# A change to a kernel

A Trainium2 kernel in raw Bass. Each change is traced through the code before it is run; then its result is given, and at the end why.

## The inputs

From the reference program:

~~~python
D_MODEL = 1024
BATCH = 1
SEQ = 1024
DEPTH = 1
HEAD_DIM = 64
N_HEADS_NSA = 8
N_KV_NSA = 2
GROUP = N_HEADS_NSA // N_KV_NSA
N_HEADS_FOX = 8
D_NSA = N_HEADS_NSA * HEAD_DIM
D_KV_NSA = N_KV_NSA * HEAD_DIM
D_FOX = N_HEADS_FOX * HEAD_DIM
CMP_BLOCK = 32
CMP_STRIDE = 16
CMP_RATIO = CMP_BLOCK // CMP_STRIDE
CMP_HIDDEN = 128
SLC_BLOCK = 64
TOP_N = 16
WINDOW = 512
NSA_Q_BLOCK = 64
Q_BLOCK = 128
ROPE_THETA = 500000.0
ROPE_DIM = HEAD_DIM // 4
D_FF = 2816
N_MOD = 9
RMS_EPS = 1e-6
NEG_INF = -1e30
FORCE_SCORE = 1e4
IN_SIZES = (D_NSA, D_KV_NSA, D_KV_NSA, D_KV_NSA, D_KV_NSA, D_KV_NSA, D_KV_NSA,
            3 * N_HEADS_NSA, D_FOX, D_FOX, D_FOX, N_HEADS_FOX, D_MODEL, D_MODEL)
D_IN = sum(IN_SIZES)
kernel_name = "macaron_nsa_fox_hybrid_adaln"
_drawn_inputs = setup_inputs
def setup_inputs(seed: int = 0) -> dict:
    key = jax.random.key(seed)
    ks = jax.random.split(key, 32)
    L, D = DEPTH, D_MODEL
    def w(k, shape, fan_in, mult=1.0):
        return jax.random.normal(k, shape, jnp.float32) * (mult * fan_in ** -0.5)
    def gain(k, shape):
        return 1.0 + 0.05 * jax.random.normal(k, shape, jnp.float32)
    return {
        'x': jax.random.normal(ks[0], (BATCH, SEQ, D), jnp.float32),
        'c': jax.random.normal(ks[1], (BATCH, D), jnp.float32),
        'positions': (jnp.arange(SEQ, dtype=jnp.int32)[None, :]
                      + jax.random.randint(ks[2], (BATCH, 1), 0, 1024, dtype=jnp.int32)),
        'w_ada': w(ks[3], (L, D, N_MOD * D), D, 0.5),
        'b_ada': 0.02 * jax.random.normal(ks[4], (L, N_MOD * D), jnp.float32),
        'g_ffn1': gain(ks[5], (L, D)),
        'w_gate1': w(ks[6], (L, D, D_FF), D),
        'w_up1': w(ks[7], (L, D, D_FF), D),
        'w_down1': w(ks[8], (L, D_FF, D), D_FF),
        'g_mix': gain(ks[9], (L, D)),
        'w_in': w(ks[10], (L, D, D_IN), D),
        'b_forget': 3.0 + 0.5 * jax.random.normal(ks[11], (L, N_HEADS_FOX), jnp.float32),
        'pe_ck': 0.5 * jax.random.normal(ks[12], (L, CMP_BLOCK, HEAD_DIM), jnp.float32),
        'w1_ck': w(ks[13], (L, CMP_BLOCK * HEAD_DIM, CMP_HIDDEN), CMP_BLOCK * HEAD_DIM),
        'w2_ck': w(ks[14], (L, CMP_HIDDEN, HEAD_DIM), CMP_HIDDEN),
        'pe_cv': 0.5 * jax.random.normal(ks[15], (L, CMP_BLOCK, HEAD_DIM), jnp.float32),
        'w1_cv': w(ks[16], (L, CMP_BLOCK * HEAD_DIM, CMP_HIDDEN), CMP_BLOCK * HEAD_DIM),
        'w2_cv': w(ks[17], (L, CMP_HIDDEN, HEAD_DIM), CMP_HIDDEN),
        'w_up_nsa': w(ks[18], (L, D_NSA, D), D_NSA),
        'w_up_fox': w(ks[19], (L, D_FOX, D), D_FOX),
        'w_o': w(ks[20], (L, D, D), D),
        'g_ffn2': gain(ks[21], (L, D)),
        'w_gate2': w(ks[22], (L, D, D_FF), D),
        'w_up2': w(ks[23], (L, D, D_FF), D),
        'w_down2': w(ks[24], (L, D_FF, D), D_FF),
        'g_final': gain(ks[25], (D,)),
    }
def setup_inputs(seed=0):
    import zlib
    import numpy as np
    out = dict(_drawn_inputs(seed))
    spreads = {}
    factors = {'b_ada': 3.886,
     'g_ffn1': 6.812,
     'g_mix': 8.0,
     'b_forget': 3.86,
     'pe_ck': 8.0,
     'w1_ck': 5.323,
     'w2_ck': 5.494,
     'g_ffn2': 7.317,
     'pe_cv': 6.234}
    for name, (base, spread) in spreads.items():
        noise = np.random.default_rng([zlib.crc32(name.encode()), seed]).standard_normal(out[name].shape)
        drawn = base * np.exp(spread * noise) if base else spread * noise
        out[name] = __import__('jax').numpy.asarray(drawn.astype(out[name].dtype))
    for name, factor in factors.items():
        out[name] = (out[name] * factor).astype(out[name].dtype)
    return out
~~~

## The kernel

This version passes the check below. Parts that the changes do not touch are left out, as marked.

~~~python
from contextlib import ExitStack
import concourse.bass as bass
from concourse import mybir
F32 = mybir.dt.float32
F32R = mybir.dt.float32r
BF16 = mybir.dt.bfloat16
I32 = mybir.dt.int32
ALU = mybir.AluOpType
ACT = mybir.ActivationFunctionType
AX = mybir.AxisListType
P = 128
D = 1024
T = 1024
NT = D // P
HALF = 512
NH = T // HALF
# ... lines 17 to 19 left out
N_MOD = 9
# ... lines 21 to 28 left out
SH1, SC1, GA1, SH2, SC2, GA2, SH3, SC3, GA3 = range(N_MOD)
def halves(h):
    return slice(h * HALF, (h + 1) * HALF)
# ... lines 32 to 63 left out
    bank, freed, owner, at = [], [], [None] * 4, 0
    for p, (u, r, k) in enumerate(A_PACKS):
        n = 1 if k * A_LEN[u][r] <= 4 else 2
        at = 0 if at + n > 4 else at
        before = [o for o in owner[at:at + n] if o is not None]
# ... lines 69 to 71 left out
        at = (at + n) % 4
    return bank, freed
def a_places():
    at, freed, live, seg, pos = [], [], [], 0, 0
    for s in range(A_ROWS):
        cols = a_len(s) * P
# ... lines 78 to 87 left out
A_PLACE, A_PLACE_FREED = a_places()
# ... lines 89 to 111 left out
GATE, UP = 0, 1
PAIRS = NF // 2
UNIT = (1, 7, 6, 2, 5, 4, 3)
PLAIN = [(0, b, 10 * r + k) for k in (1, 2) for r in (1, 2) for b in (GATE, UP)]
PRODUCTS = PLAIN + [(p, b, q) for p in range(1, PAIRS) for b in (GATE, UP) for q in UNIT]
AT = {e: g for g, e in enumerate(PRODUCTS)}
N_PROD = len(PRODUCTS)
SLOTS = [g if g < len(PLAIN) else UNIT.index(e[2]) for g, e in enumerate(PRODUCTS)]
BEFORE = [max((j for j in range(g) if SLOTS[j] == SLOTS[g]), default=None) for g in range(N_PROD)]
AHEAD = 6
PRELUDE = len(PLAIN)
# ... lines 123 to 126 left out
    at, step = {}, PRELUDE
# ... lines 128 to 146 left out
D_SUM_AT = [sum(D_SUM_OPS.get(j, 0) for j, _, _ in D_GROUPS[:g + 1]) for g in range(D_N)]
D_E = (16, 17, 26, 27, 0, 1, 2, 3, 4, 5, 6)
D_QUAD = {1: 1, 2: 3, 3: 2}
D_SUM = (7, 5, 6, 4)
# ... lines 151 to 157 stand in the diff
W_SUMS = {}
for p in range(1, PAIRS):
    for b in (GATE, UP):
        for n, early in ((3, 7), (1, 7), (2, 2 if p == 1 else 5), (4, 2)):
            if (p, b, n) not in FIRST_SUMS:
# ... lines 163 to 173 stand in the diff
def x_at_count(j):
    return 13 + j
# ... lines 176 to 200 left out
    name, at = {"M": ("ga", GA_AT), "V": ("tr", TR_AT) if j == 1 else ("ga", GA_AT), "F": ("lo", HI_OF), "R": ("rw", RW_AT)}[kind]
# ... lines 202 to 218 left out
O_SQ = [0, 1, 2, 3, 8, 9, 10, 11, 4, 5, 6, 7, 13, 15, 12, 14]
# ... lines 220 to 239 left out
def build(nc, aps, outs):
    ctx = ExitStack()
    with ctx:
        def sb(name, shape, dt=F32):
            return ctx.enter_context(nc.sbuf_tensor(name, shape, dt))
        def sem(name):
            return ctx.enter_context(nc.semaphore(name))
        KW = T
        ps = ctx.enter_context(nc.psum_tensor("ps", [P, 8, HALF], F32))
        ps_gate = ps[:, 0:2, :].rearrange("p a b -> p (a b)")
        ps_up = ps[:, 2:4, :].rearrange("p a b -> p (a b)")
        def ps_at(bank):
            return ps[:, bank, :]
# ... lines 253 to 260 left out
        f_r = nc.alloc_sbuf_tensor_at("f_r", [P, 28 * KW], F32, offset=r_at)
        def rt(at, n=1):
            tile, at = (r_main, at) if at < 28 else (r_z, at - 28)
            return tile[:, at * KW:(at + n) * KW]
        def ft(at, n=1):
            tile, at = (f_main, at) if at < 14 else (f_z, at - 14)
            return tile[:, at * KW:(at + n) * KW]
# ... lines 268 to 275 left out
        prod_hi_t = [rt(a)[:, 0:HALF] for a in slot_at]
        prod_lo_t = [rt(a)[:, HALF:T] for a in slot_at]
        pair_raw = [ft(8 + 2 * b, 2).rearrange("p (r c) -> p r c", r=2) for b in range(2)]
        quad_a = [{(i, j): pair_raw[b][:, i, halves(j)] for i in range(2) for j in range(2)} for b in range(2)]
        s3 = sb("s3", [P, HALF])
# ... lines 281 to 292 stand in the diff
        down_a = [(rt(a), rt(a + 1)) for a in (20, 24, 10)]
        down_a_raw = [ft(8), ft(9), ft(10)]
# ... lines 295 to 313 left out
        rstd_of = [ft(13), ft(16), ft(13), ft(11)]
        gains = sb("gains_sb", [P, 4, NT])
        b_ada = sb("b_ada_sb", [P, N_MOD, NT])
        mods = sb("mods", [P, N_MOD, NT])
        mods_half = sb("mods_half", [P, N_MOD, NT])
# ... lines 319 to 331 stand in the diff
        plain_raw = [ft(11), ft(11), ft(11)]
# ... lines 333 to 362 left out
        zero = sb("zero", [P, 1])
        ident_f = sb("ident_f", [P, P])
        gate_t = sb("gate_t", [P, NT, 24])
        rope_k = sb("rope_consts", [P, 2])
        pe2 = sb("pe2", [P, 2, 16])
        b_fg = sb("b_fg", [P, 1])
        w2_f = sb("w2_f", [P, 2, P])
# ... lines 370 to 403 left out
        part = ft(15)
        def scratch(name, shape, dt=F32):
            return nc.dram_tensor(name, shape, dt, kind="Internal").ap()
# ... lines 407 to 412 left out
        x_d = scratch("x_d", (NT, P, T))
        o_heads = [o_d[k].rearrange("n (e d) t -> (n e) d t", e=2) for k in range(2)]
        s_small = sem("small_in")
# ... lines 416 to 423 stand in the diff
        s_raw = sem("raw_out_up")
# ... lines 425 to 431 stand in the diff
            two = {n: [sem(f"f_{n}{k}") for k in range(2)] for n in ("row0", "raw")}
            return {**one, **two, "dg": [sem(f"f_dg{k}") for k in range(3)], "st": [sem(f"f_st{q}") for q in range(4)]}
        both = ffn_sems()
        fsem = [both, both]
# ... lines 436 to 445 left out
        fbase = [{**{n: f * (c + mix_counts.get(n, 0)) for n, c in once.items()}, "dg": [f * c for c in dg_once],
# ... lines 447 to 460 left out
        q_ = {n: sem(f"q_{n}") for n in
              ("const", "w", "rope", "pos", "sin", "own", "blk", "bh", "bl", "w2", "cmp",
               "gsg", "gtr", "gt", "frow", "fz", "fl", "cf", "cfd", "fe")}
# ... lines 464 to 485 left out
                e.wait_ge(osem["mm"], O_TILE_BEFORE[g] + 1)
# ... lines 487 to 511 left out
                e.wait_ge(nsem["sp"], SUM_P[k] + 4 * h + (0, 0, 1, 2, 0, 3)[n] + 1)
        a_of = {1: (0, 0), 2: (0, 1), 4: (1, 1), 5: (1, 0), 6: (0, 0), 3: (0, 1)}
        def source_of(g):
            p, b, q = PRODUCTS[g]
            if p == 0:
                return quad_a[b][q // 10 - 1, q % 10 - 1]
            return s3[:] if q == 7 else quad_a[b][a_of[q]]
# ... lines 519 to 536 left out
        def pair_loaded(e, f, p, b, row=1):
            s, z = fsem[f], fbase[f]
            if p == 0:
                e.wait_ge(s["row0"][b], z["row0"] + 16)
            if p > 0 or row == 1:
                e.wait_ge(s["raw"][b], z["raw"] + 16 * (p + 1))
        block = ctx.enter_context(nc.Block())
        w_pair = [(aps["wg1"], aps["wu1"]), (aps["wg2"], aps["wu2"])]
        w_even, w_odd = [aps["we1"], aps["we2"]], [aps["wo1"], aps["wo2"]]
        @block.sync
        def _(sp):
# ... lines 548 to 561 stand in the diff
                sp.dma_start(act_d[{1: 0, 3: 1, 2: 2}[q], p], act_q[q]).then_inc(s["st"][q], 16)
            def sum_stores(f, p):
                s, z = fsem[f], fbase[f]
# ... lines 565 to 583 left out
            def gate_up_loads(f, k):
# ... lines 585 to 630 left out
                if f == 0:
                    sp.dma_start(part_f.bitcast(I32), aps["pos"].partition_broadcast(P)).then_inc(q_["pos"], 16)
                sum_stores(f, last)
                down_load(f, 5)
# ... lines 635 to 641 stand in the diff
                        sp.wait_ge(s["st"][0], z["st"][0] + 64 * PAIRS)
                    sp.dma_start(x[:, n, :], aps["xT"][n] if f == 0 else x_d[n]).then_inc(s["xin"], 16)
# ... lines 644 to 662 left out
            def output(m):
# ... lines 664 to 678 stand in the diff
                sp.dma_start(pair_raw[u % 2], aps["wmix"][7 + 2 * u:9 + 2 * u].rearrange("r p c -> p r c")).then_inc(both["raw"][u % 2], 16)
# ... lines 680 to 861 left out
                output(m)
# ... lines 863 to 869 stand in the diff
            def exp_table():
                act.activation(warm[:], eps[:], ACT.Exp)
# ... lines 872 to 875 left out
                act.activation(sq_f[j % 3], x[:, X_POS[j % NT], halves(j // NT)], ACT.Square).then_inc(nsem["sq"], 1)
# ... lines 877 to 881 left out
                act.activation(sq_f[at % 3], x[:, j % NT, halves(j // NT)], ACT.Square).then_inc(nsem["sq"], 1)
            def std(k, h):
                s = nsem
                act.wait_ge(s["mm"], 2 * k + h + 1)
                act.activation(rstd_of[k][:, halves(h)], stat_of[k][h], ACT.Sqrt, bias=eps[:, 0:1],
                               scale=1.0 / D).then_inc(s["std"], 1)
# ... lines 888 to 895 stand in the diff
                               scale=nrm_a[:, k, n:n + 1]).then_inc(s["f"], 1)
            def x_high(k, q, i):
                s = nsem
                if q in (1, 2, 8, 3):
                    act.wait_ge(s["f"], 16 * k + 4 * X_ORDER.index(q) + i + 1)
                else:
                    if i == 0 and q in (4, 5):
                        act.wait_ge(both["mm"], mb["mm"] + M_PLAIN if k == 1 else fbase[k // 2]["mm"] + (4 if q == 4 else 8))
                    act.wait_ge(s["t"], x_sum_at(k, {7: 3, 6: 2, 5: 1, 4: 4}[q], i))
                act.copy(x_hi[k][q][:, i], chunk(q, i)).then_inc(s["hh"], 1)
# ... lines 906 to 912 stand in the diff
                    act.wait_ge(s["ws"], z["ws"] + W_SUM_AT[p, b, {7: 3, 5: 1, 6: 2, 3: 4}[q]])
                act.copy(prod_hi_t[SLOTS[g]], source_of(g)).then_inc(s["wh"], 1)
            def taken(f, g):
                s, z = fsem[f], fbase[f]
# ... lines 917 to 962 left out
            def plain_taken(f, i):
# ... lines 964 to 967 left out
                else:
# ... lines 969 to 975 stand in the diff
                plain_taken(f, 0)
# ... lines 977 to 998 left out
            def gate_up(f):
                for g in range(PRELUDE, N_PROD):
                    if g > PRELUDE + 2 and not late(g - 1):
                        taken(f, g - 1)
# ... lines 1003 to 1013 stand in the diff
                        for t in {2: (0,), 4: (1,), 3: (2,)}.get(q, ()):
# ... lines 1015 to 1316 left out
            def o_upper(og):
# ... lines 1318 to 1320 left out
                total, other, _ = o_part(og)
                act.copy(total, other).then_inc(asem["oa"], 1)
            def o_high(og):
                act.wait_ge(asem["oo"], og + 1)
# ... lines 1325 to 1348 stand in the diff
                plain_high(VC_T)
            down(0, 1, early_mix, mix_high)
            std(1, 1)
# ... lines 1352 to 1406 left out
            act.wait_ge(osem["mm"], O_LATE)
# ... lines 1408 to 1428 left out
        def _(pool):
# ... lines 1430 to 1445 left out
                pool.tensor_tensor(sum_p[h], sq_f[(j - 1) % 3] if n == 1 else sum_p[h], sq_f[j % 3], ALU.add).then_inc(s["sp"], 1)
# ... lines 1447 to 1452 left out
                pool.tensor_tensor(sum_p[0], sq_f[O_SQ.index(0) % 3] if j == 1 else sum_p[0], square, ALU.add).then_inc(s["sp"], 1)
# ... lines 1454 to 1469 left out
            def weight_low(f, g):
                s, z, slot = fsem[f], fbase[f], SLOTS[g]
                pool.wait_ge(s["wh"], z["wh"] + g + 1)
                pool.tensor_tensor(prod_lo_t[slot], source_of(g), prod_hi_t[slot].bitcast(F32), ALU.subtract).then_inc(s["wl"], 1)
# ... lines 1474 to 1487 left out
            def plain_low(e):
                for k in range(2):
                    pool.wait_ge(both["wh"], mb["wh"] + 2 * e + k + 1)
                    a = rt(plain_at[e][k])
                    pool.tensor_tensor(a[:, HALF:T], plain_raw[e][:, halves(k)], a[:, 0:HALF].bitcast(F32), ALU.subtract).then_inc(both["wl"], 1)
            def mix_weight_low(g):
                s = both
                pool.wait_ge(s["wh"], mb["wh"] + M_PLAIN + g + 1)
# ... lines 1496 to 1503 stand in the diff
                weight_low(0, g)
# ... lines 1505 to 1548 left out
                pool.tensor_tensor(o_w_lo[g], o_quad(*O_ORDER[g]), o_w_hi[g].bitcast(F32), ALU.subtract).then_inc(s["wl"], 1)
# ... lines 1550 to 1612 left out
        def _(dve):
# ... lines 1614 to 1635 left out
            def reciprocal(k, h):
                s = nsem
                r = rstd_of[k][:, halves(h)]
                dve.wait_ge(s["std"], 2 * k + h + 1)
                dve.reciprocal(r, r).then_inc(s["rstd"], 1)
            def shift_scale(k):
                sc = 3 * k + SC1
                dve.wait_ge(s_mods, MOD_AT[sc, 0])
                dve.scalar_tensor_tensor(nrm_a[:, k, :], mods[:, sc, :], 1.0, gains[:, k, :], ALU.add,
                                         ALU.mult).then_inc(nsem["ab"], 1)
            def x_low(k, q, i):
                s = nsem
                dve.wait_ge(s["hh"], HH[k] + x_count(q, i))
                dve.tensor_tensor(x_lo[k][q][:, i], chunk(q, i), x_hi[k][q][:, i].bitcast(F32), ALU.subtract).then_inc(s["hl"], 1)
# ... lines 1650 to 1692 left out
            def taken(f, g):
# ... lines 1694 to 1703 left out
                elif q == 5:
                    dve.tensor_tensor(p7, bank_b[b], p7, ALU.add).then_inc(s["c22"], 1)
                    if b == UP:
                        dve.wait_ge(s["c22"], z["c22"] + u + 1)
                        dve.wait_ge(s["sil"], z["sil"] + 4 * p + 2)
                        dve.tensor_tensor(act_q[3], act_q[3], p7, ALU.mult).then_inc(s["act"], 1)
                else:
                    i, n, bank = {2: (0, 1, bank_a), 4: (2, 3, bank_e), 3: (1, 4, bank_b)}[q]
                    dve.wait_ge(s["sil"], z["sil"] + 4 * p + n)
# ... lines 1713 to 1744 stand in the diff
            def plain_taken(f, i):
                s, z = fsem[f], fbase[f]
# ... lines 1747 to 1749 left out
                else:
                    dve.wait_ge(s["mm"], z["mm"] + AT[0, UP, (12, 22)[i - 2]] + 1)
                dve.wait_ge(s["sil"], z["sil"] + i + 1)
# ... lines 1753 to 1759 stand in the diff
                    t1_t3(k, i)
                weight_sum(f, 1, GATE, 3)
                weight_sum(f, 1, GATE, 1)
# ... lines 1763 to 1783 left out
            def gate_up(f):
                for g in range(PRELUDE, N_PROD):
                    if g > PRELUDE and g - 1 != AT[1, GATE, 6]:
# ... lines 1787 to 1793 stand in the diff
                        ada(p, 4 * b + UNIT.index(q))
                    if b == GATE:
                        for i in ({4: (0, 1), 3: (2, 3)} if p == 1 else {5: (0, 1), 3: (2, 3)}).get(q, ()):
# ... lines 1797 to 1812 left out
            def down_sums(f, g):
                s, z, (j, k, n), slot = fsem[f], fbase[f], D_GROUPS[g], g % 3
                e, raw, at = down_e(k, n), split2(down_w_raw[slot], n), z["ws"] + 8 * (PAIRS - 1) + D_SUM_AT[g]
# ... lines 1816 to 1830 left out
            def add_x(f, i, m, gate):
# ... lines 1832 to 1838 left out
                dve.scalar_tensor_tensor(xs, ps_at(D_BANKS[j][m]), gate[:, n:n + 1], xs, ALU.mult, ALU.add).then_inc(s["x"], 1)
            def rope_tables():
                steps = [0]
                def own(ins):
# ... lines 1843 to 1849 stand in the diff
                yield
# ... lines 1851 to 1868 left out
            def down(f, k, gate):
# ... lines 1870 to 1872 left out
                for g in range(3, D_N):
# ... lines 1874 to 1896 left out
                    if k == 1 and 36 <= g < 40:
                        for m in (2 * (g - 36), 2 * (g - 36) + 1):
                            x_low(1, (1, 2)[m // 4], m % 4)
                for m in range(4):
                    add_x(f, 6, m, gate)
# ... lines 1902 to 1926 stand in the diff
                dve.wait_ge(q_[name], n)
# ... lines 1928 to 2117 left out
                        dve.tensor_tensor(w2_lo[:], w2_f[:], w2_hi[:].bitcast(F32), ALU.subtract).then_inc(q_["w2"], 1)
# ... lines 2119 to 2248 left out
                dve.wait_ge(osem["mm"], O_AT[u, 5] + 1)
# ... lines 2250 to 2305 left out
            dve.wait_ge(nsem["rstd"], 2 * 3 + 2)
# ... lines 2307 to 2310 left out
        def _(pe):
            def stat(k, h):
# ... lines 2313 to 2315 left out
                pe.matmul(stat_of[k][h], ones_f[:], sum_p[h], start=True, stop=False)
                pe.matmul(stat_of[k][h], ones_f[:], sum_d, start=False, stop=True).then_inc(s["mm"], 1)
            def product3(out, w, wl, m, ml, start, stop):
# ... lines 2319 to 2359 stand in the diff
                pe.matmul(out, wh, lo, start=False, stop=False, skip_group_check=True)
                return pe.matmul(out, wl, hi, start=False, stop=stop, skip_group_check=True)
            def bank_ready(f, g):
                s, z = fsem[f], fbase[f]
# ... lines 2364 to 2369 left out
                elif q in (1, 7):
                    pe.wait_ge(s[("sil", "act")[b]], z[("sil", "act")[b]] + (4 * (p - 1) + (1 if q == 1 else 3)))
                if q in (2, 6):
                    pe.wait_ge(s["seed"], z["seed"] + u + 1)
                if q in (5, 4):
# ... lines 2375 to 2380 stand in the diff
                    if k == 2:
                        if h == 0:
                            pe.wait_ge(o_x[0], NT)
                            pe.wait_ge(o_x[1], o_added(4, 1))
# ... lines 2385 to 2393 stand in the diff
                                    g = AT[0, b, 10 * (r + 1) + part + 1]
# ... lines 2395 to 2401 left out
                            if k == 2 and (h, part, i) == (0, 0, 1):
                                stat(2, 1)
# ... lines 2404 to 2421 stand in the diff
                    down_ready(f, g)
# ... lines 2423 to 2432 left out
            def down_bank(f, norm, j, m):
                s, z = fsem[f], fbase[f]
# ... lines 2435 to 2441 stand in the diff
                    pe.wait_ge(s["x"], z["x"] + {6: 0, 5: 4, 4: 8, 3: 12, 2: 16}[j] + m + 1)
                    if j == 2 and m == 3:
                        pe.wait_ge(nsem["std"], 2 * norm + 1)
            def down_units(f, norm, units):
                for g, k, m in units:
# ... lines 2447 to 2451 left out
                    wh, wl = (t[:, c + m * P:c + (m + 1) * P] for t in (w_hi, w_lo))
# ... lines 2453 to 2470 left out
                pe.wait_ge(nsem["std"], 4)
# ... lines 2472 to 2728 left out
def layout(inputs):
    import numpy as np
    A = {k: np.asarray(v) for k, v in inputs.items()}
    cols = lambda w: np.ascontiguousarray(w.reshape(NT, P, -1, P).transpose(2, 1, 0, 3)).reshape(-1, P, D)
    out = {
        "xT": np.ascontiguousarray(A["x"][0].T).reshape(NT, P, T),
# ... lines 2735 to 2742 stand in the diff
    q_n, k_c, v_c, k_s, v_s, k_w, v_w, g_n, q_f, k_f, v_f, f_l, g_a, g_b = (w[:, at[i]:at[i + 1]] for i in range(14))
    gate_cols = np.zeros((D, P), w.dtype)
# ... lines 2745 to 2769 left out
def kernel(**inputs):
# ... lines 2771 to 2775 left out
    aps = {k[3:]: nc.dram_tensor(k, a.shape, mybir.dt.from_np(a.dtype), kind="ExternalInput").ap() for k, a in arrays.items()}
# ... lines 2777 to 2780 left out
~~~

## The check

Each version is built for the chip and then run in the instruction-level simulator with its race detector on. The run must end, and the outputs must be finite and agree with the reference within bounds. A version can fail by a data race, a semaphore race, a deadlock, NaN or inf, wrong values, a read of memory that it has not written, or a refusal by the build. The simulator fills memory that was never written with NaN and refuses most reads of bytes that still belong to an earlier tile. The race detector takes semaphore waits and drains, with what follows from them, as order. Queue order serves between TensorE's matmuls and transposes, except in the row-tile case below; on another engine it does not order a compute instruction's write after an earlier compute instruction's read, whatever the distance. It also counts as data races, when nothing orders them, two engines on one PSUM bank and 32-partition quadrant, reads included; two matmuls from different row tiles of one tiling mode into one bank and quadrant; and two Pool instructions in which different Q7 cores both read or both write the same 16 partitions, the cores being counted from each operand's start partition. A wait on an engine's compute instruction covers its earlier compute instructions. Most reads of SBUF or PSUM bytes last written under another tensor's name are refused, padding included.

## Change 1, to the kernel above

~~~diff
--- before.py
+++ after.py
@@ -151,7 +151,7 @@
 X_DONE = 4 * len(D_EVACS)
 X_POS = (4, 5, 6, 7, 0, 1, 2, 3)
 HL, HH = (0, 32, 64), (0, 32, 64)
-SQ = (0, NT, 3 * NT, 5 * NT)
+SQ = (0, 2 * NT, 4 * NT, 6 * NT)
 X_ORDER = (1, 2, 8, 3, 7, 6, 5, 4)
 X_SUMS = [(n, i) for i in range(4) for n in (1, 3)] + [(2, i) for i in range(4)] + [(4, i) for i in range(4)]
 FIRST_SUMS = [(1, GATE, n) for n in (3, 1, 2, 4)] + [(1, UP, n) for n in (3, 1)]
@@ -163,11 +163,15 @@
                 W_SUMS.setdefault(AT[p, b, 1] - early, []).append((p, b, n))
 W_SUM_ORDER = FIRST_SUMS + [e for g in sorted(W_SUMS) for e in W_SUMS[g]]
 W_SUM_AT = {e: k + 1 for k, e in enumerate(W_SUM_ORDER)}
-MOD_ORDER = (SC1, SH1, *range(2, N_MOD))
-MOD_STEPS = [(j, part) for j in MOD_ORDER for part in ((0, 1) if j in (GA1, GA3) else (0,))]
-MOD_AT = {e: k + 1 for k, e in enumerate(MOD_STEPS)}
-ADA_DVE = {SC1: (0, 2, 4, 5, 6, 7), SH1: (0, 2, 3, 4, 5, 6, 7)}
-ADA0 = len(ADA_DVE[SC1]) + len(ADA_DVE[SH1])
+MOD_STEPS = [(j, part) for j in range(2, N_MOD) for part in ((0, 1) if j in (GA1, GA3) else (0,))]
+MOD_AT = {e: NT + k + 1 for k, e in enumerate(MOD_STEPS)}
+MODS = NT + len(MOD_STEPS)
+ADA0 = NT
+ADA_ALL = ADA0 + NT * (N_MOD - 2)
+ADA_TILE = (20, 22, 24, 26, 4, 6, 12, 14)
+START = [("c", 0), ("r", 0)] + [("s", n) for n in range(NT)] + [("r", 1), ("c", 1)]
+SQ_AT = (0, 1, 2, 3, 0, 1, 2, 3, 0, 1, 2, 3, 1, 2, 3, 1)
+START_AT = {e: k + 1 for k, e in enumerate(START)}
 def e_loaded(f, i):
     r = 2 + i
     return (16 * (1 + 2 * (N_MOD - 2)) if r < 4 else 16) + 16 * (f + 1)
@@ -281,12 +285,9 @@
         act_q = [ft(12 + q // 2)[:, halves(q % 2)] for q in range(4)]
         p7_up, p7_gate = ft(5)[:, 0:HALF], ft(5)[:, HALF:T]
         bank_a, bank_b, bank_e = [ps_at(0), ps_at(3)], [ps_at(1), ps_at(4)], [ps_at(2), ps_at(5)]
-        ada_first = f_r[:, 0:24 * KW].rearrange("p (q t) -> p q t", q=24)
-        ada_acc = [ps_gate, ps_up]
-        x_sq = [f_r[:, (8 + n) * KW:(9 + n) * KW] for n in range(NT)]
-        ada_sum = [f_r[:, (24 + j) * KW:(25 + j) * KW] for j in range(2)]
+        ada_first = [f_r[:, a * KW:(a + 2) * KW].rearrange("p (s t) -> p s t", s=2) for a in ADA_TILE]
+        x_sq = [f_r[:, 10 * KW + k * HALF:10 * KW + (k + 1) * HALF] for k in range(4)]
         ada_raw = [ft(r) for r in range(4)]
-        ada_sb = ft(4)
         def split2(tile, n=2):
             return tile[:, 0:n * HALF].rearrange("p (k c) -> p k c", k=n)
         down_w = [(rt(a), rt(a + 1)) for a in (18, 22, 8)]
@@ -319,13 +320,15 @@
         c_raw = sb("c_raw", [P, NT])
         c_act = sb("c_act", [P, NT])
         nrm_a = sb("nrm_a", [P, 3, NT])
+        b_one = sb("b_one", [P, NT])
+        rs = sb("rs", [P, NT])
         warm = sb("warm", [P, 1])
         ones_f = sb("ones_f", [P, P])
         ones_r = sb("ones_r", [P, P], F32R)
         eps = sb("eps", [P, 1])
-        ps_mod0, ps_mod1 = ps[:, 4, 0:NT], ps[:, 5, 0:NT]
+        ps_sq, ps_r = ps[:, 4, 0:NT], ps_at(5)
+        ps_sh = ps[:, 5, 0:NT]
         ps_stat = ps[:, 6:8, :].rearrange("p a b -> p (a b)")
-        ps_mod = ps[:, 2, 0:NT]
         stat_of = [[ps_at(1 if k in (1, 3) and h == 0 else 6 + h) for h in range(NH)] for k in range(4)]
         rope_s, rope_c = ft(13), ft(12)
         ang, turns, part_f = ft(15), ft(16), ft(18)
@@ -416,8 +419,8 @@
         s_x = [sem(f"x_in{n}") for n in range(NT // 2)]
         s_ada = [sem(f"ada_in{r}") for r in range(8)]
         s_ada_used = sem("ada_used")
-        s_x_sq = sem("x_squares_paired")
-        s_mod_mm = sem("mod_mm")
+        s_sq_used = sem("x_squares_used")
+        s_start = sem("first_on_pe")
         s_mods = sem("mods_done")
         s_c = sem("c_act")
         s_const = sem("const")
@@ -425,7 +428,7 @@
         s_spill = [sem(f"x_spilled{h}") for h in range(NH)]
         s_out = sem("out_done")
         nsem = {n: sem(f"n_{n}") for n in ("sq", "sp", "sd", "mm", "std", "rstd", "u", "f", "hh", "hl", "ab", "t")}
-        s_ada_sb = sem("ada_sum_in_sbuf")
+        s_root = sem("first_root_inverse")
         def ffn_sems():
             one = {n: sem(f"f_{n}") for n in ("wh", "wl", "mm", "ws", "half", "seed", "p7", "u3", "c22", "sil", "act",
                                                  "dh", "dl", "ah", "al", "dn", "x", "xin", "ts")}
@@ -548,14 +551,12 @@
             sp.dma_start(c_raw[:], aps["c"]).then_inc(s_small, 16)
             sp.dma_start(b_ada[:], aps["b_ada"]).then_inc(s_small, 16)
             sp.dma_start(gains[:], aps["gains"]).then_inc(s_small, 16)
-            for tile, name in ((rope_k, "rope_k"), (pe2, "pe2"), (b_fg, "b_fg"), (w2_f, "w2")):
-                sp.dma_start(tile[:], aps[name]).then_inc(s_small, 16)
             def pair_load(f, p, b):
                 sp.dma_start(pair_raw[b], w_pair[f][b][2 * p:2 * p + 2].rearrange("r p c -> p r c")).then_inc(fsem[f]["raw"][b], 16)
             def pair_row(f, b, row):
                 sp.dma_start(pair_raw[b][:, row], w_pair[f][b][row]).then_inc(fsem[f][("row0", "raw")[row]][b], 16)
             def ada(j, m):
-                sp.dma_start(ada_raw[m % 4], aps["w_ada"][m * P:(m + 1) * P, j * D:(j + 1) * D]).then_inc(s_ada[m % 4], 16)
+                sp.dma_start(ada_raw[m % 4], aps["ada"][NT * (j - 2) + m]).then_inc(s_ada[m % 4], 16)
             def act_store(f, p, q):
                 s, z = fsem[f], fbase[f]
                 sp.wait_ge(s["act"], z["act"] + 4 * p + ACT_ORDER[p].index(q) + 1)
@@ -635,7 +636,7 @@
             def down_loads(f, k, stores=False):
                 s, z = fsem[f], fbase[f]
                 if f == 0:
-                    sp.wait_ge(s_mod_mm, N_MOD)
+                    sp.wait_ge(s_ada_used, ADA_ALL)
                 sp.wait_ge(nsem["hl"], HL[k] + 4 * len(X_ORDER))
                 for n in range(NT):
                     if n == 6:
@@ -664,15 +665,28 @@
                 n, h, signal, count = FINAL[m]
                 sp.wait_ge((s_fin_a, s_fin_d)[signal], count)
                 sp.dma_start(outs["outT"][n, :, halves(h)], x[:, n, halves(h)]).then_inc(s_out, 16)
-            for i in range(4):
-                sp.dma_start(x[:, 2 * i:2 * i + 2, :], aps["xT"][2 * i:2 * i + 2].rearrange("n p t -> p n t")).then_inc(s_x[i], 16)
-            for j in (SC1, SH1):
-                for i in range(4):
-                    sp.dma_start(ada_first[:, 16 * j + 2 * i:16 * j + 2 * i + 2, :],
-                                 aps["w_ada"][2 * i * P:(2 * i + 2) * P, j * D:(j + 1) * D].rearrange("(r p) c -> p r c", p=P)).then_inc(s_ada[4 * j + i], 16)
-            for row in range(2):
+            def x_first(h):
+                for i in range(2):
+                    sp.dma_start(x[:, 4 * i:4 * i + 4, halves(h)], aps["xT"][4 * i:4 * i + 4, :, halves(h)].rearrange("n p t -> p n t")
+                                 ).then_inc(s_x[2 * h + i], 16)
+            def pair_halves(j):
                 for b in (GATE, UP):
-                    pair_row(0, b, row)
+                    sp.dma_start(pair_raw[b][:, :, halves(j)], w_pair[0][b][0:2, :, halves(j)].rearrange("r p c -> p r c")
+                                 ).then_inc(fsem[0][("row0", "raw")[j]][b], 16)
+            def ada_start(n):
+                sp.dma_start(ada_first[n], aps["ada0"][n]).then_inc(s_ada[n], 16)
+            x_first(0)
+            ada_start(0)
+            pair_halves(0)
+            ada_start(1)
+            ada_start(2)
+            pair_halves(1)
+            ada_start(3)
+            x_first(1)
+            for n in range(4, NT):
+                ada_start(n)
+            for tile, name in ((rope_k, "rope_k"), (pe2, "pe2"), (b_fg, "b_fg"), (w2_f, "w2")):
+                sp.dma_start(tile[:], aps[name]).then_inc(q_["pos"], 16)
             gate_up_loads(0, 0)
             down_loads(0, 0)
             def mix_pair(u):
@@ -863,7 +877,7 @@
             sp.wait_ge(s_out, 256)
         @block.scalar
         def _(act):
-            act.wait_ge(s_small, 112)
+            act.wait_ge(s_small, 48)
             act.activation(c_act[:], c_raw[:], ACT.Silu).then_inc(s_c, 1)
             def root_table():
                 act.activation(warm[:], eps[:], ACT.Sqrt)
@@ -888,8 +902,11 @@
             def shifted(k, m):
                 s = nsem
                 n, h = SOURCE[m]
-                if m == 0:
-                    act.wait_ge(s["ab"], k + 1)
+                if k == 0:
+                    act.wait_ge(s["ab"], n + 1)
+                    act.wait_ge(s_mods, n + 1)
+                elif m == 0:
+                    act.wait_ge(s["ab"], NT + k)
                     act.wait_ge(s_mods, MOD_AT[3 * k + SH1, 0])
                 act.wait_ge(s["u"], 16 * k + m + 1)
                 act.activation(x[:, n, halves(h)], x[:, n, halves(h)], ACT.Identity, bias=mods[:, 3 * k + SH1, n:n + 1],
@@ -906,7 +923,7 @@
             def weight_high(f, g):
                 s, z = fsem[f], fbase[f]
                 p, b, q = PRODUCTS[g]
-                pair_loaded(act, f, p, b, 1 if q in (21, 22) else 0)
+                pair_loaded(act, f, p, b, 1 if q in ((12, 22), (21, 22))[f] else 0)
                 if BEFORE[g] is not None:
                     act.wait_ge(s["mm"], z["mm"] + BEFORE[g] + 1)
                 if p > 0 and q in (3, 5, 6, 7):
@@ -969,7 +986,10 @@
                     act.wait_ge(s["mm"], z["mm"] + AT[0, GATE, (12, 22)[i - 2]] + 1)
                 act.activation(act_q[q], ps_at((0, 1, 4, 5)[i]), ACT.Silu).then_inc(s["sil"], 1)
             def first_pair(f, k):
-                for m in range(4 + k // 2, 16):
+                if k == 0:
+                    shifted(0, NT)
+                    act.wait_ge(s_ada_used, ADA0)
+                for m in range(NT if k == 0 else 5, 16):
                     if k == 2 or m + 1 < 16:
                         shifted(k, m if k == 2 else m + 1)
                     x_high(k, X_ORDER[m // 4], m % 4)
@@ -1003,11 +1023,6 @@
                     if late(g - 4):
                         taken(f, g - 4)
                     p, b, q = PRODUCTS[g]
-                    if f == 0 and 2 <= p <= 8 and (b, q) == (UP, 4):
-                        if p > 2:
-                            act.wait_ge(s_mod_mm, p)
-                        act.wait_ge(s_ada_used, ADA0 + 8 * (p - 1))
-                        act.copy(ada_sb, ps_stat).then_inc(s_ada_sb, 1)
                     for j in HI_AT.get(g, ()):
                         weight_high(f, j)
                     if p == PAIRS - 1 and b == UP:
@@ -1325,24 +1340,41 @@
                 if 2 <= og < 2 * NT:
                     act.wait_ge(s_stored[og % 2], 32 * (og // 2))
                 act.copy(o_out(og)[0], o_part(og)[0]).then_inc(asem["oh"], 1)
+            def square_first(j):
+                h, n = divmod(j, NT)
+                act.wait_ge(s_x[2 * h + n // 4], 16)
+                if j == NT:
+                    act.wait_ge(nsem["mm"], 1)
+                elif j in range(4, NT):
+                    act.wait_ge(s_sq_used, j - 3)
+                elif j >= NT + 4:
+                    act.wait_ge(s_sq_used, j - 4)
+                act.activation(x_sq[SQ_AT[j]], x[:, n, halves(h)], ACT.Square).then_inc(nsem["sq"], 1)
+            def root_first(h):
+                act.wait_ge(nsem["mm"], h + 1)
+                act.activation(rs[:, 4 * h:4 * h + 4], ps_sq[:, 4 * h:4 * h + 4], ACT.Sqrt, bias=eps[:, 0:1],
+                               scale=1.0 / D).then_inc(nsem["std"], 1)
+            def spread_first(h):
+                act.wait_ge(s_start, START_AT["r", h])
+                act.copy(rstd_of[0][:, halves(h)], ps_r).then_inc(nsem["rstd"], 1)
             act.wait_ge(s_const, 3)
             root_table()
+            for j in range(NT):
+                square_first(j)
+            root_first(0)
+            spread_first(0)
+            weight_high(0, 0)
+            weight_high(0, 1)
             for n in range(NT):
-                act.wait_ge(s_x[n // 2], 16)
-                act.activation(x_sq[n], x[:, n, :], ACT.Square).then_inc(nsem["sq"], 1)
-            std(0, 0)
-            std(0, 1)
-            for g in range(2):
-                weight_high(0, g)
-            shifted(0, 0)
-            for i in range(4):
-                shifted(0, i + 1)
-                x_high(0, 1, i)
-                if i == 0:
-                    for g in range(2, 4):
-                        weight_high(0, g)
-            for g in range(4, PRELUDE):
-                weight_high(0, g)
+                shifted(0, n)
+                x_high(0, (1, 2)[n // 4], n % 4)
+                for g in {0: (2, 3), 1: (4, 5), 2: (6, 7)}.get(n, ()):
+                    weight_high(0, g)
+                for j in {3: (8, 9, 10), 4: (11, 12, 13), 5: (14, 15)}.get(n, ()):
+                    square_first(j)
+                if n == 6:
+                    root_first(1)
+            spread_first(1)
             first_pair(0, 0)
             gate_up(0)
             def mix_high():
@@ -1496,8 +1528,11 @@
                 pool.tensor_tensor(m_lo[g % M_RING], mix_source(g), m_hi[g % M_RING].bitcast(F32), ALU.subtract).then_inc(s["wl"], 1)
             for m in range(NT):
                 scaled_x(0, m)
-            for g in range(PRELUDE):
-                weight_low(0, g)
+            for i in range(1, NT):
+                pool.wait_ge(nsem["sq"], NT + i + 1)
+                if i > 1:
+                    pool.wait_ge(s_sq_used, NT + i - 2)
+                pool.tensor_tensor(x_sq[0], x_sq[0], x_sq[SQ_AT[NT + i]], ALU.add).then_inc(s_sq_used, 1)
             for m in range(NT, 16):
                 scaled_x(0, m)
             for g in range(PRELUDE, N_PROD):
@@ -1713,32 +1748,28 @@
                     dve.tensor_tensor(act_q[i], bank[b], act_q[i], ALU.mult).then_inc(s["act"], 1)
             def ada(p, m):
                 dve.wait_ge(s_ada[m % 4], 16 * (1 + 2 * (p - 2) + m // 4 + 1))
-                if m == 0:
-                    if p > 2:
-                        dve.wait_ge(s_ada_sb, p - 2)
-                    dve.tensor_scalar(ps_stat, ada_raw[0], c_act[:, 0:1], None, ALU.mult).then_inc(s_ada_used, 1)
-                else:
-                    dve.wait_ge(s_ada_used, ADA0 + 8 * (p - 2) + m)
-                    dve.scalar_tensor_tensor(ps_stat, ada_raw[m % 4], c_act[:, m:m + 1], ps_stat, ALU.mult, ALU.add).then_inc(s_ada_used, 1)
-            def ada_start(j, m):
-                w, ms = ada_first[:, 16 * j + m, :], ADA_DVE[j]
-                at = ms.index(m)
-                dve.wait_ge(s_ada[4 * j + m // 2], 16)
-                if at == 0:
-                    dve.tensor_scalar(ada_acc[j], w, c_act[:, m:m + 1], None, ALU.mult).then_inc(s_ada_used, 1)
-                else:
-                    dve.wait_ge(s_ada_used, at + (0 if j == SC1 else len(ADA_DVE[SC1])))
-                    out = ada_sum[j] if m == ms[-1] else ada_acc[j]
-                    dve.scalar_tensor_tensor(out, w, c_act[:, m:m + 1], ada_acc[j], ALU.mult, ALU.add).then_inc(s_ada_used, 1)
-            def squares_paired(i):
-                dve.wait_ge(nsem["sq"], 2 * i + 2)
-                dve.tensor_tensor(x_sq[2 * i], x_sq[2 * i], x_sq[2 * i + 1], ALU.add).then_inc(s_x_sq, 1)
-            def mod_start(j, out):
-                dve.wait_ge(s_mod_mm, MOD_ORDER.index(j) + 1)
-                dve.tensor_copy(mods[:, j, :], out).then_inc(s_mods, 1)
-            def mod(j, out):
-                dve.wait_ge(s_mod_mm, j + 1)
-                dve.tensor_tensor(mods[:, j, :], out, b_ada[:, j, :], ALU.add).then_inc(s_mods, 1)
+                if (p, m) == (2, 0):
+                    dve.wait_ge(s_start, START_AT["c", 1])
+                dve.scalar_tensor_tensor(ada_raw[m % 4], ada_raw[m % 4], 1.0, ps_stat, ALU.mult, ALU.mult,
+                                         accum_out=mods[:, p, m:m + 1]).then_inc(s_ada_used, 1)
+            def ada_scale(n):
+                dve.wait_ge(s_ada[n], 16)
+                if n == 0:
+                    dve.wait_ge(s_start, START_AT["c", 0])
+                w = ada_first[n][:, 0]
+                dve.scalar_tensor_tensor(w, w, 1.0, ps_stat, ALU.mult, ALU.mult, accum_out=mods[:, SC1, n:n + 1]).then_inc(s_ada_used, 1)
+                dve.wait_ge(s_ada_used, n + 1)
+                dve.scalar_tensor_tensor(nrm_a[:, 0, n:n + 1], mods[:, SC1, n:n + 1], b_one[:, n:n + 1], gains[:, 0, n:n + 1], ALU.add,
+                                         ALU.mult).then_inc(nsem["ab"], 1)
+            def ada_shift(n):
+                dve.wait_ge(s_start, START_AT["s", n])
+                dve.tensor_tensor(mods[:, SH1, n:n + 1], ps_sh[:, n:n + 1], b_ada[:, SH1, n:n + 1], ALU.add).then_inc(s_mods, 1)
+            def reciprocal_first(h):
+                dve.wait_ge(nsem["std"], h + 1)
+                dve.reciprocal(rs[:, 4 * h:4 * h + 4], rs[:, 4 * h:4 * h + 4]).then_inc(s_root, 1)
+            def mod(j):
+                dve.wait_ge(s_ada_used, ADA0 + NT * (j - 1))
+                dve.tensor_tensor(mods[:, j, :], mods[:, j, :], b_ada[:, j, :], ALU.add).then_inc(s_mods, 1)
                 if j in (GA1, GA3):
                     dve.wait_ge(s_mods, MOD_AT[j, 0])
                     dve.tensor_scalar(mods_half[:, j, :], mods[:, j, :], 0.5, None, ALU.mult).then_inc(s_mods, 1)
@@ -1753,7 +1784,7 @@
                 dve.tensor_tensor(act_q[q], ps_at((2, 3, 6, 7)[i]), act_q[q], ALU.mult).then_inc(s["act"], 1)
             def first_pair(f, k):
                 for q in (2, 8):
-                    for i in range(1 if (k, q) == (2, 2) else 0, 4):
+                    for i in range(4 if (k, q) == (0, 2) else 1 if q == 2 else 0, 4):
                         x_low(k, q, i)
                 for i in range(4):
                     x_low(k, 3, i)
@@ -1787,7 +1818,7 @@
                         taken(f, g - 1)
                     p, b, q = PRODUCTS[g]
                     if f == 0 and 3 <= p <= 9 and (b, q) == (GATE, 1):
-                        mod(p - 1, ps_mod)
+                        mod(p - 1)
                     for e in W_SUMS.get(g, ()):
                         weight_sum(f, *e)
                     if f == 0 and 2 <= p <= 8 and UNIT.index(q) < 4:
@@ -1843,7 +1874,7 @@
                     steps[0] += 1
                     ins.then_inc(q_["own"], 1)
                     dve.wait_ge(q_["own"], steps[0])
-                dve.wait_ge(q_["pos"], 16)
+                dve.wait_ge(q_["pos"], 80)
                 own(dve.tensor_copy(ang, part_f.bitcast(I32)))
                 yield
                 own(dve.tensor_scalar(ang, ang, rope_k[:, 0:1], 1.0, ALU.mult, ALU.mult))
@@ -1902,25 +1933,32 @@
                 square_sum(k, 14)
                 square_sum(k, 15)
                 reciprocal(k, 1)
-            dve.wait_ge(s_c, 1)
-            for i in range(4):
-                squares_paired(i)
-            ada_start(SC1, 0)
-            ada_start(SC1, 2)
-            reciprocal(0, 0)
-            for m in range(4, NT):
-                ada_start(SC1, m)
-            for m in ADA_DVE[SH1]:
-                ada_start(SH1, m)
-            mod_start(SC1, ps_mod0)
-            shift_scale(0)
-            mod_start(SH1, ps_mod1)
-            for i in range(4):
-                x_low(0, 1, i)
-            reciprocal(0, 1)
+            dve.wait_ge(s_small, 48)
+            dve.tensor_scalar(b_one[:], b_ada[:, SC1, :], 1.0, None, ALU.add).then_inc(s_root, 1)
+            def weight_low(g):
+                dve.wait_ge(fsem[0]["wh"], fbase[0]["wh"] + g + 1)
+                dve.tensor_tensor(prod_lo_t[SLOTS[g]], source_of(g), prod_hi_t[SLOTS[g]].bitcast(F32), ALU.subtract).then_inc(fsem[0]["wl"], 1)
+            ada_scale(0)
+            reciprocal_first(0)
+            weight_low(0)
+            weight_low(1)
+            ada_shift(0)
+            for n in range(NT):
+                if n + 1 < NT:
+                    ada_scale(n + 1)
+                x_low(0, (1, 2)[n // 4], n % 4)
+                if n == 0:
+                    weight_low(2)
+                    weight_low(3)
+                if n + 1 < NT:
+                    ada_shift(n + 1)
+                for g in {2: (4, 5), 3: (6, 7)}.get(n, ()):
+                    weight_low(g)
+                if n == 6:
+                    reciprocal_first(1)
             first_pair(0, 0)
             gate_up(0)
-            dve.wait_ge(s_mods, len(MOD_STEPS))
+            dve.wait_ge(s_mods, MODS)
             down(0, 1, mods_half[:, GA1, :])
             def own(name, n, ins):
                 ins.then_inc(q_[name], 1)
@@ -2319,41 +2357,50 @@
                 pe.matmul(out, w, m, start=start, stop=False)
                 pe.matmul(out, w, ml, start=False, stop=False)
                 return pe.matmul(out, wl, m, start=False, stop=stop)
-            def mod_mm(out, total):
+            def spread_c(k):
                 for m in range(NT):
-                    mm = pe.matmul(out[:, m:m + 1], total[:, m * P:(m + 1) * P], ones_f[:, 0:1], start=True, stop=True)
-                mm.then_inc(s_mod_mm, 1)
+                    mm = pe.matmul(ps_stat[:, m * P:(m + 1) * P], c_act[:, m:m + 1].to_broadcast([P, P]), ident_f[:], start=True, stop=True)
+                mm.then_inc(s_start, 1)
+            def stat_first(n):
+                pe.wait_ge(nsem["sq"], n + 1)
+                for b in range(4):
+                    mm = pe.matmul(ps_sq[:, b:b + 1], x_sq[n % 4][:, b * P:(b + 1) * P], ones_f[:, 0:1], start=False,
+                                   stop=n == NT - 1, skip_group_check=True)
+                if n == NT - 1:
+                    mm.then_inc(nsem["mm"], 1)
+                else:
+                    mm.then_inc(s_sq_used, 1)
+            def stat_second():
+                pe.wait_ge(s_sq_used, 2 * (NT - 1))
+                for b in range(4):
+                    mm = pe.matmul(ps_sq[:, 4 + b:5 + b], x_sq[0][:, b * P:(b + 1) * P], ones_f[:, 0:1], start=True, stop=True)
+                mm.then_inc(nsem["mm"], 1)
+            def spread_root(h):
+                pe.wait_ge(s_root, h + 2)
+                if h == 1:
+                    pe.wait_ge(s_mods, NT)
+                for b in range(4):
+                    mm = pe.matmul(ps_r[:, b * P:(b + 1) * P], rs[:, 4 * h + b:4 * h + b + 1].to_broadcast([P, P]), ident_f[:], start=True, stop=True)
+                mm.then_inc(s_start, 1)
+            def ada_shift(n):
+                pe.wait_ge(s_ada[n], 16)
+                if n == 0:
+                    pe.wait_ge(nsem["rstd"], 1)
+                else:
+                    pe.wait_ge(s_mods, n)
+                for k in range(NT):
+                    mm = pe.matmul(ps_sh[:, n:n + 1], ada_first[n][:, 1, k * P:(k + 1) * P], c_act[:, k:k + 1], start=k == 0, stop=k == NT - 1,
+                                   skip_group_check=True)
+                mm.then_inc(s_start, 1)
             pe.wait_ge(s_const, 3)
-            def stat_first(i):
-                pe.wait_ge(s_x_sq, i + 1)
-                for h in range(NH):
-                    mm = pe.matmul(stat_of[0][h], ones_f[:], x_sq[2 * i][:, halves(h)], start=i == 0, stop=i == 3)
-                    if i == 3:
-                        mm.then_inc(nsem["mm"], 1)
-            def ada_mm(out, j, k):
-                pe.wait_ge(s_ada[4 * j + k // 2], 16)
-                for m in range(NT):
-                    mm = pe.matmul(out[:, m:m + 1], ada_first[:, 16 * j + k, m * P:(m + 1) * P], c_act[:, k:k + 1], start=False,
-                                   stop=False, skip_group_check=True)
-                return mm
-            def ada_total(out, j):
-                pe.wait_ge(s_ada_used, len(ADA_DVE[SC1]) + (len(ADA_DVE[SH1]) if j == SH1 else 0))
-                for m in range(NT):
-                    mm = pe.matmul(out[:, m:m + 1], ada_sum[j][:, m * P:(m + 1) * P], ones_f[:, 0:1], start=False,
-                                   stop=True, skip_group_check=True)
-                return mm
-            for i in range(4):
-                stat_first(i)
+            pe.wait_ge(q_["const"], 3)
             pe.wait_ge(s_c, 1)
-            pe.wait_ge(q_["const"], 3)
-            for j, out in ((SC1, ps_mod0), (SH1, ps_mod1)):
-                pe.matmul(out, ident_f[:], b_ada[:, j, :], start=True, stop=False, skip_group_check=True)
-            ada_mm(ps_mod0, SC1, 1)
-            ada_mm(ps_mod0, SC1, 3)
-            ada_mm(ps_mod1, SH1, 1)
-            ada_total(ps_mod0, SC1).then_inc(s_mod_mm, 1)
-            ada_total(ps_mod1, SH1).then_inc(s_mod_mm, 1)
-            pe.wait_ge(nsem["std"], 2)
+            spread_c(0)
+            pe.matmul(ps_sq, ident_f[:], zero[:, 0:1].to_broadcast([P, NT]), start=True, stop=False, skip_group_check=True)
+            for j in range(NT):
+                stat_first(j)
+            spread_root(0)
+            ada_shift(0)
             def piece(g, q, k, out, start, stop):
                 wh, wl, hi, lo = prod_hi[SLOTS[g]][:, k], prod_lo[SLOTS[g]][:, k], x_hi[0][q][:, k], x_lo[0][q][:, k]
                 pe.matmul(out, wh, hi, start=start, stop=False, skip_group_check=True)
@@ -2375,6 +2422,13 @@
                     pe.wait_ge(s["u3"], z["u3"] + u + 1)
                 if q == 3:
                     pe.wait_ge(s["c22"], z["c22"] + u + 1)
+            def first_between(n):
+                if n < NT - 1:
+                    ada_shift(n + 1)
+                if n == 6:
+                    stat_second()
+                if n == 7:
+                    spread_root(1)
             def gate_up(f, k):
                 s, z = fsem[f], fbase[f]
                 for h in range(NH):
@@ -2385,9 +2439,15 @@
                         else:
                             pe.wait_ge(nsem["std"], 2 * k + 2)
                             pe.wait_ge(o_x[1], NT)
+                    if (k, h) == (0, 1):
+                        pe.wait_ge(nsem["rstd"], 2)
+                        pe.wait_ge(s_mods, NT)
+                        pe.wait_ge(s_ada_used, ADA0)
                     for part in range(2):
                         q = ((1, 2), (8, 3))[h][part]
                         for i in range(4):
+                            if (k, h) == (0, 0):
+                                first_between(4 * part + i)
                             pe.wait_ge(nsem["hl"], HL[k] + x_count(q, i))
                             for r in range(2):
                                 for b in (GATE, UP):
@@ -2404,18 +2464,15 @@
                 for g in range(PRELUDE, N_PROD):
                     p, b, q = PRODUCTS[g]
                     bank_ready(f, g)
-                    if f == 0 and 3 <= p <= 9 and (b, q) == (GATE, 7):
-                        pe.wait_ge(s_mods, MOD_AT[p - 1, 0])
+                    if f == 0 and (p, b, q) == (1, UP, 1):
+                        pe.wait_ge(s["act"], z["act"] + 4)
+                        spread_c(1)
                     out = {1: bank_a, 2: bank_a, 7: bank_e, 4: bank_e}.get(q, bank_b)[b]
                     for i in range(4):
                         if p == 1 and b == GATE:
                             pe.wait_ge(nsem["hl"], HL[k] + x_count(q, i))
                         mm = piece(g, q, i, out, q in (1, 7) and i == 0, i == 3)
                     mm.then_inc(s["mm"], 1)
-                    if f == 0 and 2 <= p <= 8 and (b, q) == (UP, 4):
-                        pe.wait_ge(s_ada_sb, p - 1)
-                        pe.wait_ge(s["sil"], z["sil"] + 4 * p + 3)
-                        mod_mm(ps_mod, ada_sb)
             def down(f, norm):
                 s, z = fsem[f], fbase[f]
                 for g in range(D_N - 2):
@@ -2435,7 +2492,7 @@
                 if j in (1, 7):
                     n = m if j == 1 else 4 + m
                     if n == 0 and f == 0:
-                        pe.wait_ge(s_ada_sb, N_MOD - 2)
+                        pe.wait_ge(s_ada_used, ADA_ALL)
                     if n >= 2:
                         pe.wait_ge(s["sil" if n < 5 else "act"], z["sil" if n < 5 else "act"] + 4 * (PAIRS - 1) + (0, 0, 1, 4, 3, 1, 3, 4)[n])
                 else:
@@ -2735,8 +2792,11 @@
         "c": np.ascontiguousarray(A["c"].reshape(NT, P).T),
         "b_ada": np.ascontiguousarray(A["b_ada"][0].reshape(N_MOD, NT, P).transpose(2, 0, 1)),
         "gains": np.ascontiguousarray(np.stack([A["g_ffn1"][0], A["g_mix"][0], A["g_ffn2"][0], A["g_final"]]).reshape(4, NT, P).transpose(2, 0, 1)),
-        "w_ada": A["w_ada"][0],
     }
+    wa = A["w_ada"][0]
+    out["ada"] = wa[:, 2 * D:].T.reshape(NT * (N_MOD - 2), P, D)
+    scale_t = wa[:, SC1 * D:(SC1 + 1) * D].T.reshape(NT, P, D)
+    out["ada0"] = np.stack([scale_t, cols(wa[:, SH1 * D:(SH1 + 1) * D])], 2)
     w = A["w_in"][0]
     sizes = (512,) + (128,) * 6 + (24, 512, 512, 512, 8, 1024, 1024)
     at = np.cumsum((0,) + sizes)
~~~

### Trace

**1. Hunks in order.**
- Constants: `SQ` 0,16,32,48; `MOD_AT` offset by 8; `MODS`, `ADA0`=8, `ADA_ALL`=64, `ADA_TILE`, `SQ_AT`, `START_AT`.
- Tiles: `ada_first` becomes eight two-row views of `f_r`; `x_sq` becomes four half rows (rows 10, 11); `ada_sum` and `ada_sb` go.
- New `b_one`, `rs`; `ps_sq` in bank 4, `ps_r` and `ps_sh` in bank 5.
- Semaphores: `s_sq_used`, `s_start`, `s_root` replace three.
- SP: `s_small` totals 48, four constants move to `q_["pos"]`, `ada` reads transposed weights, x and pair 0 load by halves.
- ACT: `shifted`, `weight_high`, `first_pair`, a new start, no copy to `ada_sb`.
- Pool: sums squares, loses prelude lows.
- DVE: `accum_out` dot products, `ada_shift`, `reciprocal_first`, prelude lows.
- PE: `spread_c`, `stat_first`, `stat_second`, `spread_root`, `ada_shift`, `first_between`, new bank waits.
- Layout: `ada`, `ada0`.

**2. Algebra of the new matmuls.** `spread_c`: stationary [k,i]=c[k,m], moving identity, so out[i,j]=c[j,m]. Column m*128+j of banks 6 and 7 holds c[m*128+j] on every partition. `scale_t[n]` row p holds the weights of output n*128+p, so the product summed into `mods[:, SC1, n:n+1]` is the right dot product. `ps_sq[:, b]` is the sum over partitions for tokens of block b, and `spread_root` returns rs[j] at column b*128+j. For the shift, `cols` gives [p, k*128+j], which is the stationary operand for chunk k. `np.stack(...,2)` gives (8,128,2,1024), which matches the [p,2,t] tiles. `ada` is (56,128,1024), indexed 8*(j-2)+m. Its array is a transposed view; the code in `kernel` that stores it is left out. Values hold.

**3. Start counts on PE.** `START_AT`: c0=1, r0=2, s0..s7=3..10, r1=11, c1=12. PE issues `spread_c(0)`, `spread_root(0)`, `ada_shift(0)`, then shift n+1 at step n, `spread_root(1)` at step 7, and `spread_c(1)` before (1,UP,1). The order matches.

**4. Squares ring.** Does a slot get overwritten early? j=4 waits `s_sq_used`≥1, the PE read of slot 0; j=7 waits 4. j=8 waits `mm`≥1, behind all eight stats. PE gives 7 increments. Pool i=1 waits sq≥10 and raises it to 8; i=2 waits 8; i=7 ends at 14, which `stat_second` wants. j=12 (slot 1) waits 8, Pool's i=1; j=15 (slot 1 again) waits 11, Pool's i=4. Could a Pool increment precede a PE one? sq≥10 lies behind j=8's wait for `mm`, which follows PE's seven. No mixed count.

**5. Accumulation bits in bank 4.** A zero matmul with start=True covers all eight columns, and stats then add with start=False. `stat_second` starts columns 4..7 one by one and clears the bank's bits, but columns 0..3 are final and were read by `root_first(0)`, which comes before the ACT squares that Pool needed. The writer of `zero` stands in left-out lines; PE waits `s_const` 3 and `q_["const"]` 3. That is the one unproved operand.

**6. Bank 5.** ACT reads `ps_r` in `spread_first(0)`, and PE shift 0 waits `rstd`≥1. DVE reads column n; PE shift n+1 waits `s_mods`≥n+1. `spread_root(1)` waits `s_mods`≥8. The second half's products in banks 4 to 7 wait `rstd`≥2, `s_mods`≥8 and `s_ada_used`≥8. These cover ACT's reads of banks 4 and 5 and DVE's reads of 5, 6 and 7. The first half's banks, 0 to 3, have no user before it.

**7. Deadlock at step 6?** PE: shift 7 needs `s_mods`≥7, given by DVE's shift 6 after PE's s6 at step 5. `stat_second` needs 14, so sq 16; ACT issued squares 14 and 15 at n=5. ACT at n=6 does `x_high` before `root_first(1)`, so DVE's `x_low` 6 proceeds. DVE then takes shift 7 and waits std≥2. PE step 6 wants hl 7, already produced. Step 7 wants `s_root`≥3: one from `b_one`, two from the reciprocals. ACT n=7 does not depend on `spread_root(1)`. The chain moves.

**8. First trips.** DVE `ada_scale(0)` waits c0; `reciprocal_first(0)` waits std 1; `weight_low(0)` waits wh 1, which ACT issues after r0, which needs `s_root` 2, already given. Lows 4,5 come at n=2 and 6,7 at n=3; PE uses them from step 4. No cycle.

**9. Same-engine reads on DVE.** The skill's Vector page warns that a `[P,1]` result read by the next op is stale without a semaphore. `nrm_a` reads `mods` and `b_one`: `dve.wait_ge(s_ada_used, n + 1)` stands between and covers `b_one`. `mod(j)` waits 8+8(j-1); for j=2 that is 16, the last ada of p=2. The half scaling waits `MOD_AT[2,0]`=9 after 8 shifts plus one.

**10. Later ada.** Each of `s_ada[0..3]` has 16 from the start, and p=2, m=0 waits 32. Totals are 8+56=64. `spread_c(1)` overwrites 6 and 7 after `act`≥z+4, the last plain multiply; pair 1 uses banks 0 to 5. DVE waits c1 first. Whether the fourth plain multiply precedes (1,UP,1) on DVE lies in left-out lines; it needs only prelude products. `down_bank` waits 64 before reusing the banks.

**11. Moved semaphores.** `ab` is 8 after the start, then `NT + k`: k=1 waits 9, correct. `rstd` gets 2 from ACT, later ones from DVE far behind. `wl`: DVE gives 8, Pool from g=8. Pool needs wh 9, whose ACT copy waits for product 0's matmul. The exact increment of that matmul is left out, but the bank-half structure puts it in h=1, after all eight lows. `q_["pos"]` totals 64+16=80, as waited. Readers of `pe2`, `b_fg` and, on ACT, `w2_f` are left out; they come after the rope work that holds this wait.

**12. Pair 0 halves.** `row0` now means column half 0, `raw` half 1. Items 12 and 22 read `quad_a[...][*, 1]`, and `((12, 22), (21, 22))[f]` waits `raw` for them. The other f keeps rows. Closed.

**13. Row overlaps.** Tiles lie at 20–27, 4–7, 12–15 and squares at 10–11. Quarters 8 and 3 are written after `act.wait_ge(s_ada_used, ADA0)`; PE's reads of the shift halves are covered by shifted(0,7)'s `s_mods`≥8. Places of quarters 1 and 2 and `slot_at` are left out; they would have to be outside the tiles. Squares are finished before `spread_first(1)`.

**14. x in place.** Pool scales half 0 behind `rstd`, after ACT's squares of that half. ACT's last squares precede `spread_first(1)`, which releases half 1. `rstd_of[0]` (`ft(13)`) is reused by `act_q` only after shifted 15, so after Pool's reads.

**15. Weighing.** No printed line fails. The riskiest new access is PE's reuse of banks 4 to 7 for the second half, closed by `pe.wait_ge(s_ada_used, ADA0)` with its two neighbours. Remaining risk is in row places, `zero` and unseen counts; if any fails, a data race is likeliest. The forecast is a pass.

Verdict before the run: it passes the check (chance of passing: 73 in 100).

### Result

The version passed the check.

## Why change 1 passed

A near version failed with a semaphore race:

~~~text
SemaphoreRace: SP (I-78) increments semaphore 100:small_in from 48 to 64 and is not ordered after DVE (I-8573)'s wait for it >= 48, which can be met by SP (I-59) (incremented it to 16), SP (I-60) (incremented it to 32), SP (I-61) (incremented it to 48) and also by SP (I-60) (incremented it to 32), SP (I-61) (incremented it to 48) and this update: on hardware the wait may pass after either.
~~~

From that version to this one (the hunks that bear on the fault; 11 others are left out):

~~~diff
--- before.py
+++ after.py
@@ -668,18 +670,22 @@
                     sp.dma_start(x[:, 4 * i:4 * i + 4, halves(h)], aps["xT"][4 * i:4 * i + 4, :, halves(h)].rearrange("n p t -> p n t")
                                  ).then_inc(s_x[2 * h + i], 16)
+            def pair_halves(j):
+                for b in (GATE, UP):
+                    sp.dma_start(pair_raw[b][:, :, halves(j)], w_pair[0][b][0:2, :, halves(j)].rearrange("r p c -> p r c")
+                                 ).then_inc(fsem[0][("row0", "raw")[j]][b], 16)
             def ada_start(n):
                 sp.dma_start(ada_first[n], aps["ada0"][n]).then_inc(s_ada[n], 16)
             x_first(0)
             ada_start(0)
-            for row in range(2):
-                for b in (GATE, UP):
-                    pair_row(0, b, row)
-            for n in range(1, 6):
+            pair_halves(0)
+            ada_start(1)
+            ada_start(2)
+            pair_halves(1)
+            ada_start(3)
+            x_first(1)
+            for n in range(4, NT):
                 ada_start(n)
-            x_first(1)
-            ada_start(6)
-            ada_start(7)
             for tile, name in ((rope_k, "rope_k"), (pe2, "pe2"), (b_fg, "b_fg"), (w2_f, "w2")):
-                sp.dma_start(tile[:], aps[name]).then_inc(s_small, 16)
+                sp.dma_start(tile[:], aps[name]).then_inc(q_["pos"], 16)
             gate_up_loads(0, 0)
             down_loads(0, 0)
@@ -1865,5 +1875,5 @@
                     ins.then_inc(q_["own"], 1)
                     dve.wait_ge(q_["own"], steps[0])
-                dve.wait_ge(q_["pos"], 16)
+                dve.wait_ge(q_["pos"], 80)
                 own(dve.tensor_copy(ang, part_f.bitcast(I32)))
                 yield
@@ -1926,16 +1936,25 @@
             dve.wait_ge(s_small, 48)
             dve.tensor_scalar(b_one[:], b_ada[:, SC1, :], 1.0, None, ALU.add).then_inc(s_root, 1)
+            def weight_low(g):
+                dve.wait_ge(fsem[0]["wh"], fbase[0]["wh"] + g + 1)
+                dve.tensor_tensor(prod_lo_t[SLOTS[g]], source_of(g), prod_hi_t[SLOTS[g]].bitcast(F32), ALU.subtract).then_inc(fsem[0]["wl"], 1)
+            ada_scale(0)
             reciprocal_first(0)
-            ada_scale(0)
+            weight_low(0)
+            weight_low(1)
             ada_shift(0)
-            x_low(0, 1, 0)
-            for n in range(1, NT):
-                ada_scale(n)
-                ada_shift(n)
-                if n > 1:
-                    x_low(0, (1, 2)[(n - 1) // 4], (n - 1) % 4)
-                if n == 7:
+            for n in range(NT):
+                if n + 1 < NT:
+                    ada_scale(n + 1)
+                x_low(0, (1, 2)[n // 4], n % 4)
+                if n == 0:
+                    weight_low(2)
+                    weight_low(3)
+                if n + 1 < NT:
+                    ada_shift(n + 1)
+                for g in {2: (4, 5), 3: (6, 7)}.get(n, ()):
+                    weight_low(g)
+                if n == 6:
                     reciprocal_first(1)
-            x_low(0, 2, 3)
             first_pair(0, 0)
             gate_up(0)
~~~

The easiest place to break was the count on `s_small`. The old kernel put seven loads on it, and ACT waited for all seven with `act.wait_ge(s_small, 112)`. Now ACT and DVE wait for 48, so any increment of that semaphore beyond the three of 16 that a wait counts must be ordered after that wait or after those three.

The near version kept the `rope_k`, `pe2`, `b_fg` and `w2_f` loads on `s_small`. The message says that DVE's wait for 48 could be met by SP (I-59), (I-60) and (I-61), or by (I-60), (I-61) and the later (I-78). I-59 to I-61 are likely the `c`, `b_ada` and `gains` loads, and I-78 the first of the four. The skill's DMA page supports the message: completion is not FIFO per issuing engine, and increments of DMAs in flight on one semaphore can fill each other's count.

This version sends the four to `.then_inc(q_["pos"], 16)`. With the positions load that makes five increments, 80 in all, and the rope code waits for exactly that: `dve.wait_ge(q_["pos"], 80)`. Both semaphores are now waited for at their full totals, so no other set of loads can meet either wait. That rule comes from the message and the DMA page.

The trace in hindsight. Step 11 comes nearest to the decisive point: it recounts `q_["pos"]` as 64+16=80. The trace never tests the other half, that `s_small` ends at 3 × 16 = 48 and both waits ask for 48; step 1 only lists the total. So the pass was forecast without closing the risk that the near version's run exposes.

Step 5 left the writer of `zero` open, step 10 the fourth plain multiply, step 11 the increment of product 0's matmul and the readers of `pe2`, `b_fg` and `w2_f`, and step 13 the places of quarters 1 and 2 and `slot_at`. These rested on left-out lines or a guess; the pass settles them for the simulator only. Chip behaviour: not run.

To carry over. When a change lowers a wait on a semaphore shared by several DMAs, check that no later DMA still increments it beyond the new count unless that increment is ordered after the wait or after the increments the wait counts, and that the semaphore which takes over the moved loads is waited for at a count that includes them, under the same condition.
